# A change to a kernel

A Trainium2 kernel in Tile for eight cores. Each change is traced through the code before it is run; then its result is given, and at the end why.

## The inputs

From the reference program:

~~~python
D_MODEL = 1024
BATCH = 1
SEQ = 1024
DEPTH = 1
CHUNK = 64
D_MIX = D_MODEL
D_CONV = D_MIX // 2
CONV_GROUPS = 8
CONV_WIDTH = 31
HEAD_DIM = 64
N_HEADS = (D_MIX - D_CONV) // HEAD_DIM
N_KV = 2
GROUP = N_HEADS // N_KV
WINDOW = 128
WINDOW_CHUNKS = WINDOW // CHUNK
IN_COLS = 2 * D_CONV + N_HEADS * HEAD_DIM + 2 * N_KV * HEAD_DIM
N_EXPERTS = 32
TOP_K = 4
D_FF = D_MODEL
SWIGLU_LIMIT = 7.0
SWIGLU_ALPHA = 1.702
EXPERT_BLOCK = 128
EPS = 1e-5
kernel_name = "hybrid_conformer_swa_sink_moe_block"
_drawn_inputs = setup_float32
def setup_float32(seed: int = 0) -> dict:
    key = jax.random.key(0)
    ks = jax.random.split(key, 20)
    f32 = jnp.float32
    nrm = lambda k, shape, s: jax.random.normal(k, shape, f32) * s
    return {
        "x": nrm(ks[0], (BATCH, SEQ, D_MODEL), 1.0),
        "norm1_g": 1.0 + nrm(ks[1], (D_MODEL,), 0.02),
        "w_in": nrm(ks[2], (D_MODEL, IN_COLS), D_MODEL ** -0.5),
        "conv_w": nrm(ks[3], (CONV_WIDTH, D_CONV), CONV_WIDTH ** -0.5),
        "conv_b": nrm(ks[4], (D_CONV,), 0.02),
        "conv_ln_g": 1.0 + nrm(ks[5], (D_CONV,), 0.02),
        "conv_ln_b": nrm(ks[6], (D_CONV,), 0.02),
        "q_norm_g": 1.0 + nrm(ks[7], (HEAD_DIM,), 0.02),
        "k_norm_g": 1.0 + nrm(ks[8], (HEAD_DIM,), 0.02),
        "sinks": nrm(ks[9], (N_HEADS,), 1.0),
        "w_out": nrm(ks[10], (D_MIX, D_MODEL), D_MIX ** -0.5),
        "norm2_g": 1.0 + nrm(ks[11], (D_MODEL,), 0.02),
        "router_w": nrm(ks[12], (D_MODEL, N_EXPERTS), D_MODEL ** -0.5),
        "router_b": nrm(ks[13], (N_EXPERTS,), 0.01),
        "w1": nrm(ks[14], (N_EXPERTS, D_MODEL, 2 * D_FF), D_MODEL ** -0.5),
        "b1": nrm(ks[15], (N_EXPERTS, 2 * D_FF), 0.02),
        "w2": nrm(ks[16], (N_EXPERTS, D_FF, D_MODEL), D_FF ** -0.5),
        "b2": nrm(ks[17], (N_EXPERTS, D_MODEL), 0.02),
    }
def setup_float32(seed=0):
    import zlib
    import numpy as np
    out = dict(_drawn_inputs(seed))
    spreads = {}
    factors = {'q_norm_g': 6.055, 'k_norm_g': 3.577, 'sinks': 4.121, 'b1': 5.498, 'b2': 6.289}
    for name, (base, spread) in spreads.items():
        noise = np.random.default_rng([zlib.crc32(name.encode()), seed]).standard_normal(out[name].shape)
        drawn = base * np.exp(spread * noise) if base else spread * noise
        out[name] = __import__('jax').numpy.asarray(drawn.astype(out[name].dtype))
    for name, factor in factors.items():
        out[name] = (out[name] * factor).astype(out[name].dtype)
    return out
def setup_inputs():
    return {k: jnp.asarray(v).astype(jnp.bfloat16) for k, v in setup_float32(0).items()}
~~~

## The kernel

This version passes the check below. Parts that the changes do not touch are left out, as marked.

~~~python
import numpy as np
import ml_dtypes
import concourse.bass as bass
from concourse import mybir
from concourse.libnrt import PhysicalAddress, get_dma_mask_from_physical
from concourse.replica_groups import logical_to_physical_core_id
BF = mybir.dt.bfloat16
F32 = mybir.dt.float32
U32 = mybir.dt.uint32
I32 = mybir.dt.int32
ET = mybir.EngineType
AF = mybir.ActivationFunctionType
OP = mybir.AluOpType
AX = mybir.AxisListType
GROUPS = [list(range(8))]
EPS = 1e-5
W = 32
NE = 4
def input_shard_spec():
    return {}
def kernel(tc, ins, outs):
    nc = tc.nc
    out = outs[0]
    PS = bass.MemoryType.PSUM
    V, S, P, T, G = nc.vector, nc.scalar, nc.sync, nc.tensor, nc.gpsimd
# ... lines 26 to 41 left out
    with ExitStack() as es:
        big = es.enter_context(tc.tile_pool(name="big", bufs=1))
        wk = es.enter_context(tc.tile_pool(name="wk", bufs=1))
        pa = es.enter_context(tc.tile_pool(name="pa", bufs=5, space=PS))
        pcp = es.enter_context(tc.tile_pool(name="pcp", bufs=1, space=PS))
        pt = es.enter_context(tc.tile_pool(name="pt", bufs=2, space=PS))
        def bank():
            return pa.tile([128, 512], F32, name="bank")
        def tbank():
            return pt.tile([128, 1024], BF, name="tbank")
        es.enter_context(tc.manual_schedule(engines={ET.PE, ET.Activation, ET.DVE, ET.SP}))
        front = es.enter_context(ExitStack())
        front.enter_context(tc.manual_schedule(engines={ET.Pool}))
        K48 = 49152
        R0 = K48 + 24576
        R1 = K48 + 32768
        F = 2 * K48
        D = 3 * K48
        M = 3 * K48 + 32768
        r0 = [R0]
        def early(shape, dtype, name):
            n = int(np.prod(shape[1:])) * (4 if dtype in (F32, U32, I32) else 2)
            t = big.tile(shape, dtype, name=name, offset=r0[0])
            r0[0] += (n + 31) // 32 * 32
            assert r0[0] <= R0 + 8192
            return t
        xb = big.tile([128, 1024], BF, name="xb", offset=M)
        xa = big.tile([128, 1024], BF, name="xa", offset=F + 30720)
        w_qkv = [big.tile([128, 2, 768], BF, name=f"w_qkv{i}", offset=F + 3072 * i) for i in range(4)]
        w_cv = [big.tile([128, 4, 1024], BF, name=f"w_cv{i}", offset=F + 12288 + 8192 * i) for i in range(2)]
        w_o = [big.tile([128, 4, 1024], BF, name=f"w_o{i}", offset=F + 32768 + 8192 * i) for i in range(2)]
        win = ins["w_in"].rearrange("(k p) f -> p k f", p=128)
        wout = ins["w_out"].rearrange("(k p) f -> p k f", p=128)
        cb = wk.tile([128, 512], BF, name="cb")
# ... lines 76 to 87 left out
        flag = wk.tile([64, 1], F32, name="flag")
# ... lines 89 to 106 left out
        lngb = big.tile([128, 2, 512], BF, name="lngb", offset=M + 14336)
# ... lines 108 to 113 left out
        b2t = big.tile([32, 1024], BF, name="b2t", offset=M + 16384)
# ... lines 115 to 118 left out
        for e in range(NE):
            base = (e % 3) * K48
            w1t.append([big.tile([128, 2048], BF, name=f"w1_{e}_{k}", offset=base + 4096 * k) for k in range(8)])
            w2t.append([big.tile([128, 2, 1024], BF, name=f"w2_{e}_{k}", offset=base + 32768 + 4096 * k) for k in range(4)])
        gate = [None]
        def gated(load):
            if gate[0] is not None:
                tc.add_manual_dep(load.ins, gate[0].ins.name,
                                  mybir.DependencyInfo(mybir.DependencyClass.Sync, mybir.DependencyReason.DATA),
                                  reason="the exchange goes before the later experts' weights")
        def load_w1(e, ks=range(8)):
            src1 = ins["w1"][bass.ds(pid * 4 + e, 1)].rearrange("o (k p) f -> p (o k) f", p=128)
            for k in ks:
                gated(P.dma_start(out=w1t[e][k][:], in_=src1[:, k, :]))
        def load_w2(e):
            src2 = ins["w2"][bass.ds(pid * 4 + e, 1)].rearrange("o (k p) f -> p (o k) f", p=128)
            for k in range(4):
                gated(P.dma_start(out=w2t[e][k][:], in_=src2[:, 2 * k:2 * k + 2, :]))
        g2b = big.tile([128, 1024], BF, name="g2b", offset=M + 12288)
        P.dma_start(out=g2b[:], in_=ins["norm2_g"][:].rearrange("(r c) -> r c", r=1).partition_broadcast(128))
        load_w1(0)
        load_w2(0)
        load_w1(1, range(4))
        nhalf = wk.tile([128, 16], F32, name="nhalf")
        V.memset(nhalf[:], -0.5)
        onesf = big.tile([128, 128], F32, name="onesf", offset=D + 32256)
# ... lines 145 to 147 left out
        oi = wk.tile([1, 9, 4], I32, name="oi")
        V.memset(oi[:], 0)
        xls, xgs, sgs = [], [], []
        for lst, nme in ((xls, "xl"), (xgs, "xg"), (sgs, "sg")):
            for i in range(3 if nme == "xl" else 2):
                t = wk.tile([128, 256], BF, name=f"{nme}{i}")
                V.memset(t[:], 0.0)
                lst.append(t)
        yc = wk.tile([128, 2, 4, 256], BF, name="yc")
        V.memset(yc[:], 0.0)
        vA = wk.tile([128, 82], F32, name="vA")
        vB = early([128, 124], BF, "vB")
        g1m = wk.tile([128, 8], F32, name="g1m")
        uh = big.tile([128, 8, 192], BF, name="uh", offset=R1)
        ul = big.tile([128, 8, 192], BF, name="ul", offset=R1 + 3072)
        uc = big.tile([128, 8, 160], BF, name="uc", offset=R1 + 6144)
        junk = big.tile([128, 1024], BF, name="junk", offset=F + 28672)
        wm = tbank()
        for i in range(16):
            T.transpose(wm[:, (i % 8) * 128:(i % 8 + 1) * 128], cb[:, 0:128], ident)
        tb0 = tbank()
        for k in range(8):
            T.transpose(tb0[:, k * 128:(k + 1) * 128], xb[:, k * 128:(k + 1) * 128], ident)
# ... lines 171 to 175 left out
        tg = pcp.tile([128, 512], F32, name="pc")
        T.matmul(tg[:, 0:8], lhsT=rowsA[0:8, :], rhs=ident[0:8, 0:8], start=True, stop=True)
        V.tensor_scalar(out=g1m[:], in0=tg[:, 0:8], scalar1=-1.0, scalar2=None, op0=OP.add)
        tb1 = tbank()
        for k in range(8):
            T.transpose(tb1[:, k * 64:(k + 1) * 64], xa[0:64, k * 128:(k + 1) * 128], ident[0:64, 0:64])
# ... lines 182 to 190 left out
        e2 = wk.tile([128, 2], F32, name="e2")
        ms = wk.tile([128, 2], F32, name="ms")
        rab = wk.tile([128, 2], F32, name="rab")
# ... lines 194 to 199 left out
        diag = big.tile([128, 4, 31, 128], BF, name="diag", offset=D)
# ... lines 201 to 204 left out
        def taps(eng, ct, t0):
            tn = min(4, 31 - t0)
            if eng is S:
                for t in range(t0, t0 + tn):
                    S.activation(out=diag[:, ct, t, :], in_=ident, func=AF.Copy, scale=vBf[:, t * 4 + ct:t * 4 + ct + 1])
                return
            eng.tensor_tensor(out=diag[:, ct, t0:t0 + tn, :], in0=ident.unsqueeze(1).to_broadcast([128, tn, 128]),
                              in1=vB3[:, ct, t0:t0 + tn].unsqueeze(2).to_broadcast([128, tn, 128]), op=OP.mult)
        dgb = big.tile([128, 128], F32, name="dgb", offset=D + 31744)
# ... lines 214 to 226 left out
        for p in onG[:9]:
            taps(G, *p)
        pskB, pskA, psq = bank(), bank(), bank()
        for c in range(4):
            for grp in range(2):
                for i, u in enumerate((uh, ul)):
                    for kk in range(2):
                        k = 2 * c + kk
                        f = dict(start=(i == 0 and k == 0), stop=(i == 1 and k == 7))
                        if grp == 0:
                            T.matmul(pskB[:, 0:256], lhsT=u[:, k, 64:192], rhs=w_qkv[c][:, kk, 512:768], **f)
                            T.matmul(pskA[:, 0:256], lhsT=u[:, k, 0:128], rhs=w_qkv[c][:, kk, 512:768], **f)
                        else:
                            T.matmul(psq[:, 0:512], lhsT=u[:, k, 64:192], rhs=w_qkv[c][:, kk, 0:512], **f)
        tbv = tbank()
        T.transpose(tbv[:, 0:82], rowsA[:], ident[0:82, 0:82])
        V.tensor_copy(vA[:], tbv[:, 0:82])
        g2T = vA[:, 8:16]
        gqk = wk.tile([64, 1], F32, name="gqk")
# ... lines 246 to 248 left out
        b1l = wk.tile([128, 64], F32, name="b1l")
        V.tensor_scalar(out=b1l[:], in0=vA[:, 16:80], scalar1=1.0, scalar2=None, op0=OP.add)
        pb = pcp.tile([128, 512], F32, name="pc")
# ... lines 252 to 255 left out
        ssq = wk.tile([128, 12], F32, name="ssq")
        sq = big.tile([128, 512], F32, name="sq", offset=M + 10240)
        sq2 = big.tile([128, 256], F32, name="sq2", offset=R1 + 15104)
        rq = wk.tile([128, 12], F32, name="rq")
        qn = big.tile([128, 8, 64], F32, name="qn", offset=R1 + 9984)
        kn = big.tile([128, 2, 2, 64], F32, name="kn", offset=R1 + 12032)
# ... lines 262 to 274 left out
        for i, (ps, r) in enumerate(((pskA, ra), (pskB, rb))):
# ... lines 276 to 279 left out
        for i, ps in enumerate((pskA, pskB)):
            V.tensor_tensor(out=kn[:, i], in0=ps[:, 0:128].rearrange("p (h d) -> p h d", d=64),
                            in1=rq[:, 8 + 2 * i:10 + 2 * i].unsqueeze(2).to_broadcast([128, 2, 64]), op=OP.mult)
        z = big.tile([128, 4, 160], BF, name="z", offset=R1 + 8704)
        kT = big.tile([64, 2, 2, 128], F32, name="kT", offset=R1 + 4096)
        qT = big.tile([64, 2, 8, 64], F32, name="qT", offset=R1)
        rb2 = rbh[:].unsqueeze(1).to_broadcast([128, 2, 160])
        gss = [big.tile([128, 2, 160], F32, name=f"gs{cp}", offset=F + 9216 + 1280 * cp) for cp in range(2)]
        def conv_in(cp):
            pv, pg = bank(), bank()
            for part, ps in ((1, pg), (0, pv)):
                for c2 in range(2):
                    col = part * 512 + (cp * 2 + c2) * 128
                    for k in range(8):
                        T.matmul(ps[:, c2 * 160:(c2 + 1) * 160], lhsT=w_cv[k // 4][:, k % 4, col:col + 128], rhs=uc[:, k, :],
                                 start=(k == 0), stop=(k == 7))
            return pv, pg
        def gate_a(cp, pg):
            V.tensor_tensor(out=gss[cp][:], in0=pg[:, 0:320].rearrange("p (c t) -> p c t", c=2), in1=rb2, op=OP.mult)
            S.activation(out=gss[cp][:], in_=gss[cp][:], func=AF.Tanh)
        def gate_b(cp, pv):
            V.scalar_tensor_tensor(out=gss[cp][:], in0=gss[cp][:], scalar=1.0, in1=rb2, op0=OP.add, op1=OP.mult)
            V.tensor_tensor(out=z[:, cp * 2:cp * 2 + 2, :], in0=gss[cp][:], in1=pv[:, 0:320].rearrange("p (c t) -> p c t", c=2), op=OP.mult)
# ... lines 303 to 307 left out
        pv1, pg1 = conv_in(1)
        tk = bank()
        for i in range(4):
            T.transpose(tk[0:64, i * 128:(i + 1) * 128], kn[:, i // 2, i % 2, :], identf[:])
        S.activation(out=kT[:].rearrange("p a g c -> p (a g c)"), in_=tk[0:64, 0:512], func=AF.Copy, scale=gqk[:])
        for hh in range(2):
            tq = bank()
            for h in range(4):
                T.transpose(tq[0:64, h * 128:(h + 1) * 128], qn[:, hh * 4 + h, :], identf[:])
            dst = qT[:, :, hh * 4:(hh + 1) * 4, :].rearrange("p c h t -> p h c t")
            src = tq[0:64, :].rearrange("p (h c t) -> p h c t", h=4, c=2)
            if hh == 0:
                S.activation(out=dst, in_=src, func=AF.Copy)
                gate_a(1, pg1)
# ... lines 322 to 324 left out
        mx = wk.tile([128, 2, 4], F32, name="mx")
        nmx = wk.tile([128, 2, 4], F32, name="nmx")
        den = wk.tile([128, 2, 4], F32, name="den")
        esk = wk.tile([128, 2, 4], F32, name="esk")
        ex = big.tile([128, 2, 4, 128], BF, name="ex", offset=R1 + 13056)
        pn = big.tile([128, 2, 4, 128], BF, name="pn", offset=R1 + 6144)
        pT = big.tile([128, 2, 4, 128], BF, name="pT", offset=R1 + 9984)
        mixT = big.tile([128, 8, 128], BF, name="mixT", offset=M + 2048)
        scs = [bank(), bank()]
        for c in range(2):
            for hp in range(4):
# ... lines 336 to 355 left out
        st = wk.tile([128, 4, 6], F32, name="st")
        mv = wk.tile([128, 2], F32, name="mv")
        rl = wk.tile([128, 1], F32, name="rl")
        pc = pcp.tile([128, 512], F32, name="pc")
        def conv(ct):
            acc = pc[:, ct * 128:(ct + 1) * 128] if ct < 3 else pc3[:, 0:128]
            T.matmul(acc, lhsT=ones[0:1, :], rhs=cvb[:, ct * 128:(ct + 1) * 128], start=True, stop=False)
            for tap in range(31):
                T.matmul(acc, lhsT=z[:, ct, 2 + tap:130 + tap], rhs=diag[:, ct, tap, :],
                         start=False, stop=(tap == 30))
        pc3 = bank()
        for ct in range(3):
            conv(ct)
        for c in range(2):
            tb = tbank()
            for hp in range(4):
                T.transpose(tb[:, hp * 128:(hp + 1) * 128], pn[:, c, hp, :], ident)
            S.activation(out=pT[:, c].rearrange("p a b -> p (a b)"), in_=tb[:, 0:512], func=AF.Copy)
        for ct in range(3):
            V.bn_stats(out=st[:, ct, :], in_=pc[:, ct * 128:(ct + 1) * 128])
# ... lines 376 to 381 left out
        for c in range(2):
            ov = bank()
            ovs.append(ov)
            for hp in range(4):
                T.matmul(ov[:, hp * 128:(hp + 1) * 128], lhsT=vv[c][:, hp // 2, :, :], rhs=pT[:, c, hp, :], start=True, stop=True)
            for h2 in range(2):
                S.activation(out=mixT[h2 * 64:(h2 + 1) * 64, 4:8, c * 64:(c + 1) * 64],
                             in_=ov[h2 * 64:(h2 + 1) * 64, :].rearrange("p (h a t) -> p h a t", h=4, a=2)[:, :, h2, :], func=AF.Copy)
        ph = [bank(), bank()]
        for n in range(2):
            T.matmul(ph[n][:], lhsT=ident, rhs=xb[:, n * 512:(n + 1) * 512], start=True, stop=False)
# ... lines 393 to 395 left out
        y1 = big.tile([128, 512], F32, name="y1", offset=F)
        th = big.tile([128, 512], F32, name="th", offset=F + 2048)
        zs = big.tile([128, 512], BF, name="zs", offset=F + 4096)
# ... lines 399 to 405 left out
        for i, v_ in enumerate(hv):
            V.scalar_tensor_tensor(out=zs[:, v_], in0=th[:, v_], scalar=1.0, in1=y1[:, v_], op0=OP.add, op1=OP.mult)
            tbz = tbank()
            for c2 in range(2):
                ct = 2 * i + c2
# ... lines 411 to 415 left out
        h = big.tile([128, 1024], F32, name="h", offset=M + 4096)
        hT = big.tile([128, 8, 128], F32, name="hT", offset=F + 5120)
        vn = big.tile([128, 1024], BF, name="vn", offset=M + 8192)
        vcols = [slice(0, 512), slice(512, 768), slice(768, 1024)]
        vall = [big.tile([128, 8, v_.stop - v_.start], BF, name=f"vall{v_.start}", offset=D + 16 * v_.start) for v_ in vcols]
        msg = wk.tile([128, 32], BF, name="msg")
        msga = wk.tile([128, 8, 4], BF, name="msga")
# ... lines 423 to 425 left out
        def to_all(i, dst, src, **how):
            how = how or dict(repeat="R p f -> S p R f")
            to_wait.append((cc.sems[i], cc.remote_dma_broadcast_einops(dst, src, remote_sem=cc.sems[i], **how), dst))
        ss2 = wk.tile([128, 2], F32, name="ss2")
        r2 = wk.tile([128, 1], F32, name="r2")
# ... lines 431 to 437 left out
        for n in range(2):
            ps = bank()
            for k in range(4):
                T.transpose(ps[:, k * 128:(k + 1) * 128], h[:, (n * 4 + k) * 128:(n * 4 + k + 1) * 128], identf[:])
# ... lines 442 to 448 left out
        for i in range(2):
            to_all(i, vall[i][:], vn[:, vcols[i]])
        pl = bank()
        for k in range(8):
            T.matmul(pl[:, 0:32], lhsT=hT[:, k, :], rhs=rwf[:, k, :], start=(k == 0), stop=(k == 7))
# ... lines 454 to 459 left out
        i8f = early([128, 8], F32, "i8f")
        V.tensor_copy(i8f[:], i8[:])
        oh = early([128, 32, 4], F32, "oh")
        V.tensor_tensor(out=oh[:], in0=iota.unsqueeze(2).to_broadcast([128, 32, 4]),
                        in1=i8f[:, 0:4].unsqueeze(1).to_broadcast([128, 32, 4]), op=OP.is_equal)
        mskb = early([128, 32], BF, "mskb")
        with nc.allow_low_precision("0 or 1"):
            V.tensor_reduce(out=mskb[:], in_=oh[:], axis=AX.X, op=OP.add)
        pr = bank()
        T.matmul(pr[:, 0:32], lhsT=tri, rhs=mskb[:], start=True, stop=True)
        rk = early([128, 32], F32, "rk")
        V.tensor_scalar(out=rk[:], in0=mskb[:], scalar1=-1000.0, scalar2=1000.0, op0=OP.mult, op1=OP.add)
        gate[0] = V.tensor_tensor(out=msg[:], in0=rk[:], in1=pr[:, 0:32], op=OP.add)
        to_all(3, msga[:], msg[:].rearrange("p (s f) -> p s f", f=4), rearrange="R p S f -> S p R f")
        to_all(2, vall[2][:], vn[:, vcols[2]])
        for sem, inc, dst in to_wait:
            cc.wait_inc(sem, inc, acquire=[dst])
        gb.close()
        ge = early([128, 32], F32, "ge")
        nm = wk.tile([128, 1], F32, name="nm")
        V.tensor_scalar(out=nm[:], in0=m8[:, 0:1], scalar1=-1.0, scalar2=None, op0=OP.mult)
        S.activation(out=ge[:], in_=lg[:], func=AF.Exp, bias=nm[:])
        gm = early([128, 32], F32, "gm")
        gs = wk.tile([128, 1], F32, name="gsum")
        V.scalar_tensor_tensor(out=gm[:], in0=ge[:], scalar=1.0, in1=mskb[:], op0=OP.mult, op1=OP.mult, accum_out=gs[:])
        V.reciprocal(out=gs[:], in_=gs[:])
        gt = wk.tile([128, 32], BF, name="gt")
        V.tensor_scalar(out=gt[:], in0=gm[:], scalar1=gs[:], scalar2=None, op0=OP.mult)
        key = wk.tile([1, 32], F32, name="key")
        pcnt = bank()
        T.matmul(pcnt[0:1, 0:32], lhsT=ones[:, 0:1], rhs=mskb[:], start=True, stop=True)
        wmb = pcp.tile([128, 512], F32, name="pc")
        for i in range(5):
            T.matmul(wmb[:], lhsT=ident, rhs=cb[:], start=True, stop=True)
        V.scalar_tensor_tensor(out=key[:], in0=pcnt[0:1, 0:32], scalar=float(W), in1=cb[0:1, 257:289], op0=OP.is_gt, op1=OP.mult)
        top = wk.tile([1, 16], F32, name="top")
        ov = wk.tile([1, 18], I32, name="ov")
        V.max(out=top[:, 0:8], in_=key[:])
        V.tensor_copy(ov[:, 0:1], top[:, 0:1])
        S.activation(out=sgs[0][:, 0:1], in_=nhalf[:, 0:1], func=AF.Sigmoid)
        load_w1(1, range(4, 8))
        load_w2(1)
        XC = 3 * K48 + 16384
        def overflow():
            spot = [XC + 8192]
            def late(shape, dtype, name):
                n = int(np.prod(shape[1:])) * (4 if dtype in (F32, U32, I32) else 2)
                t = big.tile(shape, dtype, name=name, offset=spot[0])
                spot[0] += (n + 31) // 32 * 32
                assert spot[0] <= XC + 16384
                return t
            worst = nc.values_load(ov[0:1, 0:1], min_val=0, max_val=32, skip_runtime_bounds_check_because="1 + an expert's index, or 0")
            WX = 128 - W
            with tc.If(worst > 0):
                V.match_replace(out=key[:], in_to_replace=top[:, 0:8], in_values=key[:], imm_value=0.0)
                V.max(out=top[:, 8:16], in_=key[:])
                V.tensor_copy(ov[:, 0:16], top[:])
                V.tensor_scalar(out=top[:], in0=top[:], scalar1=0.5, scalar2=None, op0=OP.is_gt)
                nov = late([1, 1], F32, "nov")
                V.tensor_reduce(out=nov[:], in_=top[:], axis=AX.X, op=OP.add)
                V.tensor_copy(ov[:, 16:17], nov[:])
                times = nc.values_load(ov[0:1, 16:17], min_val=1, max_val=16, skip_runtime_bounds_check_because="512 / 33 < 16")
                with tc.For_i(0, times, 1) as it:
                    e1 = nc.values_load(ov[0:1, bass.ds(it, 1)], engines=[ET.SP, ET.DVE], min_val=1, max_val=32,
                                        skip_runtime_bounds_check_because="1 + an expert's index")
                    ex_ = e1 - 1
                    wa = [big.tile([128, 2048], BF, name=f"wa{k}", offset=F + 4096 * k) for k in range(8)]
                    wb = [big.tile([128, 2, 1024], BF, name=f"wb{k}", offset=F + 32768 + 4096 * k) for k in range(4)]
                    b1r = late([16, 128], BF, "b1r")
                    P.dma_start(out=b1r[:], in_=ins["b1"][bass.ds(ex_, 1), :].rearrange("o (r c) -> (o r) c", c=128))
                    srca = ins["w1"][bass.ds(ex_, 1)].rearrange("o (k p) f -> p (o k) f", p=128)
                    srcb = ins["w2"][bass.ds(ex_, 1)].rearrange("o (k p) f -> p (o k) f", p=128)
                    for k in range(8):
                        P.dma_start(out=wa[k][:], in_=srca[:, k, :])
                    for k in range(4):
                        P.dma_start(out=wb[k][:], in_=srcb[:, 2 * k:2 * k + 2, :])
                    tb = tbank()
                    T.transpose(tb[:, 0:16], b1r[:], ident[0:16, 0:16])
                    b1x = late([128, 16], F32, "b1x")
                    V.tensor_copy(b1x[:], tb[:, 0:16])
                    V.tensor_scalar(out=b1x[:, 8:16], in0=b1x[:, 8:16], scalar1=1.0, scalar2=None, op0=OP.add)
                    pk = late([128, WX], BF, "pk")
                    V.tensor_tensor(out=pk[:], in0=cb[:, 256 + W:384], in1=msg[:, bass.ds(ex_, 1)].to_broadcast([128, WX]), op=OP.is_equal)
                    pkg = late([128, WX], BF, "pkg")
                    V.tensor_tensor(out=pkg[:], in0=pk[:], in1=gt[:, bass.ds(ex_, 1)].to_broadcast([128, WX]), op=OP.mult)
                    over = spot[0]
                    vo = late([128, 1024], BF, "vo")
                    for v_, va in zip(vcols, vall):
                        V.tensor_copy(vo[:, v_].unsqueeze(1), va[:, bass.ds(pidv, 1), :])
                    xx = late([128, 8, WX], BF, "xx")
                    for hh in range(2):
                        ps = bank()
                        for k in range(4):
                            T.matmul(ps[:, k * WX:(k + 1) * WX], lhsT=vo[:, (hh * 4 + k) * 128:(hh * 4 + k + 1) * 128], rhs=pk[:], start=True, stop=True)
                        V.tensor_copy(xx[:, hh * 4:hh * 4 + 4, :], ps[:, 0:4 * WX].rearrange("p (k w) -> p k w", k=4))
                    ax = late([128, 8, WX], BF, "ax")
                    xgx, xlx, sgx = (late([128, WX], BF, n_) for n_ in ("xgx", "xlx", "sgx"))
                    for j in range(8):
                        ps = bank()
                        for part in range(2):
                            for k in range(8):
                                T.matmul(ps[:, part * 256:part * 256 + WX], lhsT=wa[k][:, part * 1024 + j * 128:part * 1024 + (j + 1) * 128],
                                         rhs=xx[:, k, :], start=(k == 0), stop=(k == 7))
                        V.tensor_scalar(out=xgx[:], in0=ps[:, 0:WX], scalar1=b1x[:, j:j + 1], scalar2=7.0, op0=OP.add, op1=OP.min)
                        S.activation(out=sgx[:], in_=xgx[:], func=AF.Sigmoid, scale=1.702)
                        V.tensor_scalar(out=xlx[:], in0=ps[:, 256:256 + WX], scalar1=b1x[:, 8 + j:9 + j], scalar2=8.0, op0=OP.add, op1=OP.min)
                        V.scalar_tensor_tensor(out=xlx[:], in0=xlx[:], scalar=-6.0, in1=xgx[:], op0=OP.max, op1=OP.mult)
                        V.tensor_tensor(out=ax[:, j, :], in0=sgx[:], in1=xlx[:], op=OP.mult)
                    tb = tbank()
                    T.transpose(tb[0:WX, 0:128], pkg[:], ident)
                    ct_ = late([WX, 128], BF, "ct_")
                    S.activation(out=ct_[:], in_=tb[0:WX, 0:128], func=AF.Copy)
                    yx = big.tile([WX, 1024], BF, name="yx", offset=over)
                    for n in range(2):
                        ps = bank()
                        for j in range(8):
                            T.matmul(ps[0:WX, :], lhsT=ax[:, j, :], rhs=wb[j // 2][:, j % 2, n * 512:(n + 1) * 512], start=(j == 0), stop=(j == 7))
                        S.activation(out=yx[:, n * 512:(n + 1) * 512], in_=ps[0:WX, :], func=AF.Copy)
                        ps = bank()
                        T.matmul(ps[:], lhsT=ct_[:], rhs=yx[:, n * 512:(n + 1) * 512], start=True, stop=True)
                        V.tensor_tensor(out=h[:, n * 512:(n + 1) * 512], in0=ps[:], in1=h[:, n * 512:(n + 1) * 512], op=OP.add)
        sel = big.tile([128, 32, W], BF, name="sel", offset=M + 12288)
        xc = [[big.tile([128, 4, 256], BF, name=f"xc{e}{hh}", offset=XC + 4096 * e + 2048 * hh) for hh in range(2)] for e in range(2)]
        actc = big.tile([128, 8, 256], BF, name="actc", offset=M + 8192)
        ys = big.tile([128, 2, 4, 2, 8, 16], BF, name="ys", offset=M + 12288)
        mlt = wk.tile([128, 8, 4], BF, name="mlt")
        pick = wk.tile([128, NE, 8, W], BF, name="pick")
        def offsets():
            V.tensor_scalar(out=mlt[:], in0=msga[:], scalar1=float(W), scalar2=None, op0=OP.is_lt)
            po = bank()
            for s in range(8):
                T.matmul(po[0:1, 4 * s:32].rearrange("p (a b) -> p a b", b=4), lhsT=ones[:, 0:1],
                         rhs=mlt[:, s, :].unsqueeze(1).to_broadcast([128, 8 - s, 4]), start=(s == 0), stop=(s == 7))
            pick_one(0)
            V.tensor_copy(oi[:, 1:8, :].rearrange("p a b -> p (a b)"), po[0:1, 0:28])
            V.tensor_scalar(out=oi[:, 8, :], in0=po[0:1, 28:32], scalar1=16.0, scalar2=None, op0=OP.max)
        def pick_one(e):
            V.tensor_tensor(out=pick[:, e], in0=iota.unsqueeze(1).to_broadcast([128, 8, W]),
                            in1=msga[:, :, e:e + 1].to_broadcast([128, 8, W]), op=OP.is_equal)
        bounds = dict(min_val=0, max_val=256 - W, skip_runtime_bounds_check_because="sums of at most 7 counts clamped to 32")
        nb = dict(min_val=16, max_val=256, skip_runtime_bounds_check_because="sum of 8 counts clamped to 32")
        PEt, At, Vt = ET.PE, ET.Activation, ET.DVE
        offs, sr = {}, {}
        ysends = []
        def dyn(ap, et, e):
            return ap.shape_from_register(sr[et, e])
        def load_offs(e):
            _, offs[e] = nc.values_load_multi_w_load_instructions(oi[0:1, 0:8, e], engines=[Vt, At], **bounds)
        def vtok(s, k):
            i = 0 if k < 4 else k // 2 - 1
            c = k * 128 - vcols[i].start
            return vall[i][:, s, c:c + 128]
        def gather_mm(e, b):
            s0, k0 = 4 * (b // 2), 4 * (b % 2)
            ps = bank()
            for i in range(4):
                for k in range(4):
                    T.matmul(ps[:, i * 128 + k * 32:i * 128 + (k + 1) * 32], lhsT=vtok(s0 + i, k0 + k),
                             rhs=pick[:, e, s0 + i, :], start=True, stop=True)
            return ps
        def gather_out(e, b, ps):
            for i in range(4):
                dst = xc[e][b % 2][:, :, bass.ds(offs[e][4 * (b // 2) + i], W)]
                src = ps[:, i * 128:(i + 1) * 128].rearrange("p (k w) -> p k w", k=4)
                if b % 2 == 0:
                    V.tensor_copy(dst, src)
                else:
                    S.activation(out=dst, in_=src, func=AF.Copy)
        def spread(e, half, srcs, eng=None):
            for s in srcs:
                (S.copy if eng is S else V.tensor_copy)(ys[:, half, :, :, s, :],
                              yc[:, half, :, bass.ds(offs[e][s], W)].rearrange("p k (h r) -> p k h r", h=2))
        def w1_mm(e, j):
            ps = bank()
            for part in range(2):
                col = part * 1024 + j * 128
                for k in range(8):
                    T.matmul(dyn(ps[:, part * 256:(part + 1) * 256], PEt, e), lhsT=w1t[e][k][:, col:col + 128],
                             rhs=dyn(xc[e][k // 4][:, k % 4, :], PEt, e), start=(k == 0), stop=(k == 7))
            return ps
        def act_a(e, j, ps):
            bc = 16 + e * 16 + j
            V.tensor_scalar(out=dyn(xgs[j % 2][:], Vt, e), in0=dyn(ps[:, 0:256], Vt, e), scalar1=vA[:, bc:bc + 1], scalar2=7.0, op0=OP.add, op1=OP.min)
            S.activation(out=dyn(xls[j % 3][:], At, e), in_=dyn(ps[:, 256:512], At, e), func=AF.Identity, bias=b1l[:, e * 16 + 8 + j:e * 16 + 9 + j])
        def act_b(e, j):
            xl, xg, sg = xls[j % 3], xgs[j % 2], sgs[j % 2]
            S.activation(out=sg[:], in_=xg[:], func=AF.Sigmoid, scale=1.702)
            V.tensor_scalar(out=xl[:], in0=xl[:], scalar1=8.0, scalar2=-6.0, op0=OP.min, op1=OP.max)
        def act_m(e, j):
            xl, xg = xls[j % 3], xgs[j % 2]
            V.tensor_tensor(out=xl[:], in0=xl[:], in1=xg[:], op=OP.mult)
        def act_c(e, j):
            V.tensor_tensor(out=actc[:, j, :], in0=sgs[j % 2][:], in1=xls[j % 3][:], op=OP.mult)
        def give_back(e, cols=slice(0, 1024), sem=None):
            sem = cc.sems[e if sem is None else sem]
            inc = cc.remote_dma_broadcast_einops(yr[e][:, :, cols], ysends[e][:, :, cols], remote_sem=sem,
                                                 rearrange="R (S r) f c -> S (R r) f c")
            return lambda: cc.wait_inc(sem, inc, acquire=[yr[e][:, :, cols]])
        if True:
            offsets()
# ... lines 660 to 664 left out
            def length(eng, et, e):
                if et not in nvs:
                    _, nvs[et] = nc.values_load_multi_w_load_instructions(oi[0:1, 8, :], engines=[et], **nb)
                eng.move_shape([eng.shape_register(e)], [[(1, nvs[et][e])]])
                sr[et, e] = eng.shape_register(e)
                if et != PEt:
                    eng.move_shape([eng.shape_register(4 + e)], [[(1, nvs[et][e]), (256, 2)]])
                    sr[et, e, 2] = eng.shape_register(4 + e)
            for eng, et in ((V, Vt), (T, PEt), (S, At)):
                length(eng, et, 0)
            for e in range(1, NE):
                length(T, PEt, e)
            cT = big.tile([128, 8, 8, 16], BF, name="cT", offset=M + 2048)
            def choose():
                V.tensor_tensor(out=sel[:], in0=iota.unsqueeze(1).to_broadcast([128, 32, W]),
                                in1=msg[:].unsqueeze(2).to_broadcast([128, 32, W]), op=OP.is_equal)
                sel4 = sel[:].rearrange("p (R e) (h r) -> p h e R r", e=4, h=2)
                gth3 = gt[:].rearrange("p (R e) -> p e R", e=4)
                for hh in range(2):
                    G.tensor_tensor(out=cT[:, hh * 4:(hh + 1) * 4, :, :], in0=sel4[:, hh],
                                    in1=gth3.unsqueeze(3).to_broadcast([128, 4, 8, 16]), op=OP.mult)
            def w2_piece(e, p):
                ps = bank()
                for i in range(2):
                    d = 2 * p + i
# ... lines 690 to 699 left out
            def rows(e, half, both=False):
                if half == 0:
                    ysends.append(big.tile([128, 2, 1024], BF, name=f"ysend{e}", offset=XC + 4096 * e))
                cols = slice(half * 512, (half + 1) * 512)
                tb = tbank()
                tbs = [tb, tbank()] if both else [tb, tb]
                for hh in range(2):
                    for k in range(4):
                        T.transpose(tbs[hh][:, hh * 512 + k * 128:hh * 512 + (k + 1) * 128],
                                    ys[:, half, k, hh].rearrange("p s r -> p (s r)"), ident)
                if both:
                    S.activation(out=ysends[e][:, 0, cols], in_=tbs[0][:, 0:512], func=AF.Copy)
                    V.tensor_copy(ysends[e][:, 1, cols], tbs[1][:, 512:1024])
                else:
                    S.activation(out=ysends[e][:, :, cols], in_=tb[:].rearrange("p (h c) -> p h c", h=2), func=AF.Copy)
            yr = []
            def combine_early(n):
                T.matmul(pf[n][:], lhsT=gT[:], rhs=b2t[:, n * 512:(n + 1) * 512], start=True, stop=False)
                for e in range(2):
                    for hh in range(2):
                        T.matmul(pf[n][:], lhsT=cmb[:, hh * 4 + e, :], rhs=yr[e][:, hh, n * 512:(n + 1) * 512], start=False, stop=False)
            for e in range(NE):
                for j in range(8):
                    ps = w1_mm(e, j)
                    act_a(e, j, ps)
                    if j > 0:
                        act_b(e, j - 1)
                    if j > 1:
                        act_c(e, j - 2)
                    if j > 0:
                        act_m(e, j - 1)
                    if j < 2 and e > 0:
                        spread(e - 1, 1, range(4 * j, 4 * j + 4))
                    if j == 1 and e + 1 < NE:
                        pick_one(e + 1)
                    if j == 2 and e + 1 < NE:
                        load_offs(e + 1)
                    if j == 3 and e + 1 < NE:
                        length(V, Vt, e + 1)
                        length(S, At, e + 1)
                    if j == 3 and e == 0:
                        overflow()
                        front.close()
                        load_w1(2)
                        load_w2(2)
                        xc += [[big.tile([128, 4, 256], BF, name=f"xc{i}{hh}", offset=XC + 4096 * i + 2048 * hh) for hh in range(2)] for i in (2, 3)]
                    if j == 4 and e == 0:
                        choose()
                act_b(e, 7)
                act_c(e, 6)
                act_m(e, 7)
                act_c(e, 7)
                if e == 0:
                    cmb = big.tile([128, 8, 128], BF, name="cmb", offset=M)
                    tb = tbank()
                    for f in range(8):
                        T.transpose(tb[:, f * 128:(f + 1) * 128], cT[:, f, :, :].rearrange("p a b -> p (a b)"), ident)
                    S.activation(out=cmb[:].rearrange("p a b -> p (a b)"), in_=tb[:], func=AF.Copy)
                    gT = wk.tile([32, 128], BF, name="gT")
                    tb = tbank()
                    T.transpose(tb[0:32, 0:128], gt[:], ident)
                    S.activation(out=gT[:], in_=tb[0:32, 0:128], func=AF.Copy)
                if e > 0:
                    rows(e - 1, 0)
                    rows(e - 1, 1)
                if e == 3:
                    back = [give_back(2)]
                    for wait in front_back:
                        wait()
                if e + 1 < NE:
                    for b in range(4):
                        gather_out(e + 1, b, gather_mm(e + 1, b))
                for p in range(4):
                    if e == 3 and p == 2:
                        spread(3, 0, range(8))
                    w2_piece(e, p)
                    if e < 3 and p == 2:
                        spread(e, 0, range(8))
                    if e == 3 and p == 2:
                        rows(3, 0)
                        back.append(give_back(3, slice(0, 512), 3))
                    if e == 3 and p == 3:
                        spread(3, 1, range(5, 8), S)
                        spread(3, 1, range(5))
                        pf = [bank(), bank()]
                        combine_early(0)
                        rows(3, 1, True)
                        back.append(give_back(3, slice(512, 1024), 4))
                        combine_early(1)
                if e == 0:
                    load_w1(3)
                    load_w2(3)
                if e == 1:
                    every = [big.tile([128, 8, 512], BF, name=f"every{n}", offset=K48 + 16384 + 8192 * n) for n in range(2)]
                    yr = [big.tile([128, 2, 1024], BF, name=f"yr{i}", offset=K48 + 4096 * i) for i in range(NE)]
                if e == 2:
                    rb = es.enter_context(ExitStack())
                    cc = rb.enter_context(tc.collective(replica_groups=GROUPS, shared_outs=[t[:] for t in yr + every], sems=7))
                    front_back = [give_back(0), give_back(1)]
            for wait in back:
                wait()
        outv = out[0].rearrange("(r p) f -> p r f", p=128)
        obs = []
        for n in range(2):
            for hh in range(2):
                T.matmul(pf[n][:], lhsT=cmb[:, hh * 4 + 2, :], rhs=yr[2][:, hh, n * 512:(n + 1) * 512], start=False, stop=False)
        for n in range(2):
            for hh in range(2):
                T.matmul(pf[n][:], lhsT=cmb[:, hh * 4 + 3, :], rhs=yr[3][:, hh, n * 512:(n + 1) * 512], start=False, stop=(hh == 1))
            ob = big.tile([128, 512], BF, name=f"ob{n}", offset=3 * K48 + 1024 * n)
            V.tensor_tensor(out=ob[:], in0=pf[n][:], in1=h[:, n * 512:(n + 1) * 512], op=OP.add)
            obs.append(ob)
            for arm in tc.SwitchCoreId([ET.Pool], n=128):
                rank = arm.logical % 8
                first = arm.logical - rank
                if rank:
                    to = PhysicalAddress.from_phys(logical_to_physical_core_id(first, 0), node_id=arm.node_id_4)
                    cc.remote_dma(every[n][:, rank, :], ob[:], remote_sem=cc.sems[5 + n], pid=to.pnc, routing_id=to.rid,
                                  dma_engine_mask=get_dma_mask_from_physical(arm.pa.phys, to.phys))
                else:
                    total = sum(get_dma_mask_from_physical(logical_to_physical_core_id(first + r, 0), arm.pa.phys).bit_count()
                                for r in range(1, 8))
                    cc.wait_inc(cc.sems[5 + n], total, acquire=[every[n][:]])
        rb.close()
        with tc.If(pid == 0):
            for n in range(2):
                P.dma_start(out=outv[:, 0:1, n * 512:(n + 1) * 512], in_=obs[n][:].unsqueeze(1))
                P.dma_start(out=outv[:, 1:8, n * 512:(n + 1) * 512], in_=every[n][:, 1:8, :])
~~~

## The check

Each version is built for the chip and then run in the instruction-level simulator with its race detector on. The run must end, and the outputs must be finite and agree with the reference within bounds. A version can fail by a data race, a semaphore race, a deadlock, NaN or inf, wrong values, a read of memory that it has not written, or a refusal by the build. The simulator fills memory that was never written with NaN and refuses most reads of bytes that still belong to an earlier tile. Tile gives a tile its slot at its first write; tiles of one tag take their slots in the order in which the code first writes them, while other ready work may be reordered; a deadlock over slots is found when the kernel is built.

## Change 1, to the kernel above

~~~diff
--- before.py
+++ after.py
@@ -497,16 +497,19 @@
         V.max(out=top[:, 0:8], in_=key[:])
         V.tensor_copy(ov[:, 0:1], top[:, 0:1])
         S.activation(out=sgs[0][:, 0:1], in_=nhalf[:, 0:1], func=AF.Sigmoid)
+        front.close()
         load_w1(1, range(4, 8))
         load_w2(1)
+        load_w1(2)
+        load_w2(2)
         XC = 3 * K48 + 16384
         def overflow():
-            spot = [XC + 8192]
+            spot = [XC]
             def late(shape, dtype, name):
                 n = int(np.prod(shape[1:])) * (4 if dtype in (F32, U32, I32) else 2)
                 t = big.tile(shape, dtype, name=name, offset=spot[0])
                 spot[0] += (n + 31) // 32 * 32
-                assert spot[0] <= XC + 16384
+                assert spot[0] <= XC + 8192
                 return t
             worst = nc.values_load(ov[0:1, 0:1], min_val=0, max_val=32, skip_runtime_bounds_check_because="1 + an expert's index, or 0")
             WX = 128 - W
@@ -519,7 +522,13 @@
                 V.tensor_reduce(out=nov[:], in_=top[:], axis=AX.X, op=OP.add)
                 V.tensor_copy(ov[:, 16:17], nov[:])
                 times = nc.values_load(ov[0:1, 16:17], min_val=1, max_val=16, skip_runtime_bounds_check_because="512 / 33 < 16")
+                banks = [bank() for _ in range(3)]
+                tb = tbank()
                 with tc.For_i(0, times, 1) as it:
+                    turn = [0]
+                    def next_bank():
+                        turn[0] += 1
+                        return banks[turn[0] % 3]
                     e1 = nc.values_load(ov[0:1, bass.ds(it, 1)], engines=[ET.SP, ET.DVE], min_val=1, max_val=32,
                                         skip_runtime_bounds_check_because="1 + an expert's index")
                     ex_ = e1 - 1
@@ -533,7 +542,6 @@
                         P.dma_start(out=wa[k][:], in_=srca[:, k, :])
                     for k in range(4):
                         P.dma_start(out=wb[k][:], in_=srcb[:, 2 * k:2 * k + 2, :])
-                    tb = tbank()
                     T.transpose(tb[:, 0:16], b1r[:], ident[0:16, 0:16])
                     b1x = late([128, 16], F32, "b1x")
                     V.tensor_copy(b1x[:], tb[:, 0:16])
@@ -548,14 +556,14 @@
                         V.tensor_copy(vo[:, v_].unsqueeze(1), va[:, bass.ds(pidv, 1), :])
                     xx = late([128, 8, WX], BF, "xx")
                     for hh in range(2):
-                        ps = bank()
+                        ps = next_bank()
                         for k in range(4):
                             T.matmul(ps[:, k * WX:(k + 1) * WX], lhsT=vo[:, (hh * 4 + k) * 128:(hh * 4 + k + 1) * 128], rhs=pk[:], start=True, stop=True)
                         V.tensor_copy(xx[:, hh * 4:hh * 4 + 4, :], ps[:, 0:4 * WX].rearrange("p (k w) -> p k w", k=4))
                     ax = late([128, 8, WX], BF, "ax")
                     xgx, xlx, sgx = (late([128, WX], BF, n_) for n_ in ("xgx", "xlx", "sgx"))
                     for j in range(8):
-                        ps = bank()
+                        ps = next_bank()
                         for part in range(2):
                             for k in range(8):
                                 T.matmul(ps[:, part * 256:part * 256 + WX], lhsT=wa[k][:, part * 1024 + j * 128:part * 1024 + (j + 1) * 128],
@@ -565,21 +573,20 @@
                         V.tensor_scalar(out=xlx[:], in0=ps[:, 256:256 + WX], scalar1=b1x[:, 8 + j:9 + j], scalar2=8.0, op0=OP.add, op1=OP.min)
                         V.scalar_tensor_tensor(out=xlx[:], in0=xlx[:], scalar=-6.0, in1=xgx[:], op0=OP.max, op1=OP.mult)
                         V.tensor_tensor(out=ax[:, j, :], in0=sgx[:], in1=xlx[:], op=OP.mult)
-                    tb = tbank()
                     T.transpose(tb[0:WX, 0:128], pkg[:], ident)
                     ct_ = late([WX, 128], BF, "ct_")
                     S.activation(out=ct_[:], in_=tb[0:WX, 0:128], func=AF.Copy)
                     yx = big.tile([WX, 1024], BF, name="yx", offset=over)
                     for n in range(2):
-                        ps = bank()
+                        ps = next_bank()
                         for j in range(8):
                             T.matmul(ps[0:WX, :], lhsT=ax[:, j, :], rhs=wb[j // 2][:, j % 2, n * 512:(n + 1) * 512], start=(j == 0), stop=(j == 7))
                         S.activation(out=yx[:, n * 512:(n + 1) * 512], in_=ps[0:WX, :], func=AF.Copy)
-                        ps = bank()
+                        ps = next_bank()
                         T.matmul(ps[:], lhsT=ct_[:], rhs=yx[:, n * 512:(n + 1) * 512], start=True, stop=True)
                         V.tensor_tensor(out=h[:, n * 512:(n + 1) * 512], in0=ps[:], in1=h[:, n * 512:(n + 1) * 512], op=OP.add)
         sel = big.tile([128, 32, W], BF, name="sel", offset=M + 12288)
-        xc = [[big.tile([128, 4, 256], BF, name=f"xc{e}{hh}", offset=XC + 4096 * e + 2048 * hh) for hh in range(2)] for e in range(2)]
+        xc = [[big.tile([128, 4, 256], BF, name=f"xc{e}{hh}", offset=XC + 4096 * e + 2048 * hh) for hh in range(2)] for e in range(NE)]
         actc = big.tile([128, 8, 256], BF, name="actc", offset=M + 8192)
         ys = big.tile([128, 2, 4, 2, 8, 16], BF, name="ys", offset=M + 12288)
         mlt = wk.tile([128, 8, 4], BF, name="mlt")
@@ -737,12 +744,6 @@
                     if j == 3 and e + 1 < NE:
                         length(V, Vt, e + 1)
                         length(S, At, e + 1)
-                    if j == 3 and e == 0:
-                        overflow()
-                        front.close()
-                        load_w1(2)
-                        load_w2(2)
-                        xc += [[big.tile([128, 4, 256], BF, name=f"xc{i}{hh}", offset=XC + 4096 * i + 2048 * hh) for hh in range(2)] for i in (2, 3)]
                     if j == 4 and e == 0:
                         choose()
                 act_b(e, 7)
@@ -786,6 +787,7 @@
                         rows(3, 1, True)
                         back.append(give_back(3, slice(512, 1024), 4))
                         combine_early(1)
+                        overflow()
                 if e == 0:
                     load_w1(3)
                     load_w2(3)
~~~

### Trace

1. The diff, hunk by hunk.
   - `front.close()` moves ahead of `load_w1(1, range(4, 8))`, and `load_w1(2)`/`load_w2(2)` now follow `load_w2(1)`. This touches Pool's scheduling mode, the SP queue and bytes `F..F+49152`.
   - `spot` starts at `XC`, with limit `XC + 8192`.
   - Three `bank()` tiles and one `tbank()` are made in the `If`, before the `For_i`. `next_bank` rotates over the three, and later `tb` calls disappear.
   - `xc` is made for all four experts at once.
   - The call of `overflow()` moves from expert 0, `j == 3`, to expert 3, `p == 3`, after `combine_early(1)`.

2. Early load of expert 2. `w1t[2]` fills F to F+32768 and `w2t[2]` fills F+32768 to F+49152. The tiles shown there are `y1`, `th`, `zs`, `hT`, `w_qkv`, `w_cv`, `w_o`, `gss`, `xa` and `junk`. Their printed readers all stand before the load: `hT`, for example, is last read by the `pl` matmuls. Is a later read of these names left? None is printed. Tile orders the loads after the old accessors, and `gated` still adds the edge from the `msg` instruction. On the SP queue the loads of expert 1 precede them, and nothing they wait for depends on a later SP instruction.

3. Does `wa`/`wb` now hit live weights? They use F to F+49152, exactly expert 2's place. At the new call expert 2's last readers (`w1_mm(2, ...)`, `w2_piece(2, ...)`) lie one expert back. Expert 3 sits at base 0, because 3 % 3 = 0. In the old position the order was reversed, `wa` first and expert 2 after. Both orders give disjoint lifetimes in code order, and the DMA writes are made to wait for PE's reads.

4. Scratch size, with WX = 96. `nov` 32, `b1r` 256, `b1x` 64, `pk` 192 and `pkg` 192 sum to 736. `vo` 2048 gives 2784, `xx` 1536 gives 4320, `ax` 1536 gives 5856, three of 192 give 6432, and `ct_` 256 gives 6688. The limit is 8192. `yx` takes 2048 bytes at `over`, exactly `vo`'s bytes, and `vo` is finished after the `xx` matmuls.

5. Who owns XC to XC+8192 then? First `diag`; then `xc[0]` and `xc[1]`, last read by `w1_mm(0)` and `w1_mm(1)`; then `ysends[0]` and `ysends[1]`. The latter are sources of `give_back(0)` and `give_back(1)`, started at the end of expert 2. Could the scratch overwrite a source still being sent? The waits in `front_back` concern arrivals in the own `yr`, so they do not by themselves prove that the own sends were read. The remaining guard is Tile's access history: the send names `ysends[e][:, :, cols]` as its source, so a new tile on those bytes has to wait for that accessor's release. `ysends[2]` and `ysends[3]`, the sends most recently started, lie at XC+8192 and above, outside the scratch. This access is new inside the open collective and stays the one to weigh.

6. Incoming traffic during the branch. `yr` covers K48 to K48+16384 and `every` covers K48+16384 to K48+32768. The scratch and weights lie at 2·K48 and above, so peers' writes do not meet it. A core that overflows starts its last waits later, but its own sends precede the branch in code.

7. PSUM slots. Pool `pa` has 5. `pf` takes two, first written by `combine_early(0)` and `combine_early(1)`. Does a sixth live bank arise? The loop makes no `bank()` of its own; the three tiles fill the remaining slots. `turn` runs while tracing: the `hh` passes use indices 1, 2; `j = 0..7` use 0, 1, 2, 0, 1, 2, 0, 1; the `n` passes use 2, 0 and then 1, 2. The first writes are in the order 1, 2, 0. The slots must be free of `w2_piece`'s banks; `w2_piece` is partly left out, so its evacuation is not traced. No `bank()` call follows the branch. Totals: 5 + 1 + 2 = 8 banks.

8. Open accumulation. `pf` groups stay open across the branch while its matmuls use `start=True`. The Trainium skill's PSUM page limits such a clear to the written bank and quadrants, and the three tiles occupy other banks than `pf`. The later `start=False` matmuls into `pf` thus still accumulate.

9. Reuse of one `tb`. The first transpose writes columns 0:16, read by `V.tensor_copy(b1x...)`. The second writes `tb[0:96, 0:128]`, read by ScalarE. The overwrite of columns 0:16 must wait for the DVE read; it is the same tile, so Tile sees the hazard. On the next trip the back edge's all-engine barrier separates the ScalarE read from the new transpose. `pt` has 2 slots: `rows(3, 1, True)` holds two, both read by the two copies ahead of the branch. The loop then needs one.

10. Operands of the moved body. `vall` at D to D+16384 is needed whole; `ob0` and `ob1` overlay its start but come after the branch. `msg`, `gt`, `key`, `top`, `ov` and `cb` are separate `wk` tiles with distinct names. `h` holds M+4096 to M+8192, between `cT` (ends M+4096) and `actc` (starts M+8192), so it survives. Is `h` read before the correction? Its next printed reader is the `ob` addition, after the branch, and `pf` does not contain the overflow term, so each term is counted once. No name captured by `overflow` is rebound between definition and call in the printed lines.

11. `xc` for experts 2 and 3: `tile()` takes no slot, and the first write is `gather_out(2, ...)` at the end of expert 1. The bytes XC+8192 to XC+16384 are no longer scratch, so no write interferes.

12. Pool's mode. After the early close, `choose()` and everything later on Pool are automatically scheduled, which they already were; what is lost is the block boundary of the old `If` between the first collective and these instructions. `gb.close()` precedes, and `choose` reads `sel` and `gt` through tracked tiles. The collective's waits in `back` follow the branch. `SwitchCoreId` arms already hold control flow inside the same collective, so a branch there is not a new kind of thing. The semaphore resets of the `For_i` concern Tile's own semaphores; the Trainium skill does not say how `cc.sems` behave there.

13. Weighing. Space, lifetimes and values close on printed lines, and so do the banks but for `w2_piece`'s evacuation. The riskiest new access is the scratch over `ysends[0]` and `ysends[1]` while the collective is open; it closes through the source operand named in `give_back`, which Tile tracks. Behind it stand a semaphore complaint from the loop inside the collective, and a slot cycle with `pf`, which the three fixed banks avoid. The forecast is a pass, with moderate doubt.

Verdict before the run: it passes the check (chance of passing: 70 in 100).

### Result

The version passed the check.

## Why change 1 passed

A near version deadlocked:

~~~text
concourse.bass_interp.DeadlockException: Deadlock detected!
Tile bank_2794 (needed by I-2723, BassTileConditionalBlock from kernel.py::516) is waiting for a slot of tag 'bank' (without tag= or offset=, a tile's tag is its name) of pool 'pa' (bufs=5); only 2 of that tag's slots are held (by bank_2691, bank_2692), but this control-flow block can't start until as many are free as its body uses.
If the tiles on a line above must be live at the same time, raise bufs= for their tag or give some of them another tag.
Core 0, ins I-3020, InstMatmult from kernel.py::803 deadlocked waiting for instruction I-2723, BassTileConditionalBlock from kernel.py::516 to start in instruction I-3020
[cut]
~~~

From that version to this one (the hunks that bear on the fault; 2 others are left out):

~~~diff
--- before.py
+++ after.py
@@ -523,5 +523,11 @@
                 V.tensor_copy(ov[:, 16:17], nov[:])
                 times = nc.values_load(ov[0:1, 16:17], min_val=1, max_val=16, skip_runtime_bounds_check_because="512 / 33 < 16")
+                banks = [bank() for _ in range(3)]
+                tb = tbank()
                 with tc.For_i(0, times, 1) as it:
+                    turn = [0]
+                    def next_bank():
+                        turn[0] += 1
+                        return banks[turn[0] % 3]
                     e1 = nc.values_load(ov[0:1, bass.ds(it, 1)], engines=[ET.SP, ET.DVE], min_val=1, max_val=32,
                                         skip_runtime_bounds_check_because="1 + an expert's index")
@@ -552,5 +557,5 @@
                     xx = late([128, 8, WX], BF, "xx")
                     for hh in range(2):
-                        ps = bank()
+                        ps = next_bank()
                         for k in range(4):
                             T.matmul(ps[:, k * WX:(k + 1) * WX], lhsT=vo[:, (hh * 4 + k) * 128:(hh * 4 + k + 1) * 128], rhs=pk[:], start=True, stop=True)
@@ -559,5 +564,5 @@
                     xgx, xlx, sgx = (late([128, WX], BF, n_) for n_ in ("xgx", "xlx", "sgx"))
                     for j in range(8):
-                        ps = bank()
+                        ps = next_bank()
                         for part in range(2):
                             for k in range(8):
@@ -575,9 +579,9 @@
                     yx = big.tile([WX, 1024], BF, name="yx", offset=over)
                     for n in range(2):
-                        ps = bank()
+                        ps = next_bank()
                         for j in range(8):
                             T.matmul(ps[0:WX, :], lhsT=ax[:, j, :], rhs=wb[j // 2][:, j % 2, n * 512:(n + 1) * 512], start=(j == 0), stop=(j == 7))
                         S.activation(out=yx[:, n * 512:(n + 1) * 512], in_=ps[0:WX, :], func=AF.Copy)
-                        ps = bank()
+                        ps = next_bank()
                         T.matmul(ps[:], lhsT=ct_[:], rhs=yx[:, n * 512:(n + 1) * 512], start=True, stop=True)
                         V.tensor_tensor(out=h[:, n * 512:(n + 1) * 512], in0=ps[:], in1=h[:, n * 512:(n + 1) * 512], op=OP.add)
~~~

The tightest place is PSUM pool `pa`, with `bufs=5`. At its new position `overflow()` runs after `combine_early(0)` and `combine_early(1)`. Both `pf` banks are therefore held across the `If`, and their last matmuls and the `ob` additions come after it.

The rule comes from the message: the block "can't start until as many are free as its body uses". `banks = [bank() for _ in range(3)]` makes the body use three slots, and 2 + 3 = 5. `next_bank` then reuses those tiles without asking for another slot.

The near version calls `bank()` at each place instead: 2 + 8 + 4 = 14 calls in one traced trip, rotating through the tag's slots. The message shows only two held, by `bank_2691` and `bank_2692` (likely `pf`). Three free slots were not enough, so the body likely needed all five. I-3020, likely a final `pf` matmul, waits for the block I-2723, while the block waits for `pf` to be released.

The original kernel has the same calls, but runs `overflow()` at `j == 3` of expert 0, before `pf` exists. In the printed lines no bank has to stay live across that block.

On a chip. No chip run of this version is shown, and a pass in the simulator leaves that open.

The trace in hindsight. Step 7 decided it: two `pf` banks plus three fixed tiles make five, and step 13 names the "slot cycle with `pf`". It tested for a sixth live bank; the message gives the stricter form, that the whole block reserves its slots before starting.

Step 6 is false in part. "its own sends precede the branch in code" holds for the `give_back` sends, but the `cc.remote_dma` sends of `ob` follow the branch. A core also does not start a wait at `cc.wait_inc`: by default the call only declares a count, and later accesses to the buffers in `acquire=` are held for it. The verdict does not suffer, because whatever a core can wait for from a peer in the branch comes from sends that precede the branch in code on every core. The scratch sum of 6688 bytes, the rotation and the address ranges all recount.

Step 7 left `w2_piece`'s evacuation open because its lines are partly left out. Step 12 left open how the loop and the collective's semaphores interact. The pass settles the first for the build and the simulator. It settles the second only if a simulated core took the branch `worst > 0`, which nothing printed shows. Step 5's reuse of `ysends[0]` and `ysends[1]` was ranked riskiest; it raised no fault, with the same reservation about the branch.

To carry over. When a conditional block in Tile is moved to a point where PSUM tiles stay live across it, add the slots its body uses per tag to the slots held across it, and compare the sum with `bufs`. Hoisting a fixed set of tiles and rotating over them caps the body's share.
